# A change to a kernel

A Trainium2 kernel in Tile for eight cores. Each change is traced through the code before it is run; then its result is given, and at the end why.

## The inputs

From the reference program:

~~~python
D_MODEL = 2048
BATCH = 1
SEQ = 128
DEPTH = 2
DEC_BATCH = 1
DEC_SEQ = 128
PAST_LEN = 128
GRID_W = 64
A_WIDTH = 1024
A_HEADS = 8
A_DK = A_WIDTH // A_HEADS
A_DV = A_WIDTH // A_HEADS
B_WIDTH = 1024
B_GROUPS = 4
B_CHUNK = 128
C_GROUPS = 4
SCAN_CHUNK = 64
D_FF = 5632
CONV_W = 3
N_HGRN_LAYERS = (DEPTH + 1) // 2
IN_WIDTH_0 = 5 * A_WIDTH + 2 * B_WIDTH
IN_SPLITS = (A_WIDTH, 2 * A_WIDTH, 3 * A_WIDTH, 4 * A_WIDTH, 5 * A_WIDTH, 5 * A_WIDTH + B_WIDTH)
EPS = 1e-6
kernel_name = 'hybrid_hgrn2_gmlp_fnet_convffn_diffusion_step'
_first_inputs = setup_float32
_narrow_inputs = setup_float32
~~~

The reference program's inputs, by name, type and shape, before any split over the cores:

~~~text
x_prompt: bfloat16 [1, 128, 2048]
x_sample: bfloat16 [1, 128, 2048]
state_l0_hgrn: bfloat16 [1, 2, 8, 128, 128]
c: bfloat16 [1, 2048]
c_ctx: bfloat16 [2048]
mod_w_0: bfloat16 [2048, 12288]
mod_b_0: bfloat16 [12288]
norm1_0: bfloat16 [2048]
w_in_0: bfloat16 [2048, 7168]
hgrn_lb: bfloat16 [2, 2, 1024]
hgrn_gnorm_0: bfloat16 [128]
gmlp_vnorm_0: bfloat16 [1024]
gmlp_ws_0: bfloat16 [4, 128, 128]
gmlp_bs_0: bfloat16 [4, 128]
w_out_0: bfloat16 [2048, 2048]
norm2_0: bfloat16 [2048]
ffn_up_0: bfloat16 [2048, 11264]
ffn_conv_w_0: bfloat16 [3, 11264]
ffn_conv_b_0: bfloat16 [11264]
ffn_down_0: bfloat16 [5632, 2048]
mod_w_1: bfloat16 [2048, 12288]
mod_b_1: bfloat16 [12288]
norm1_1: bfloat16 [2048]
w_out_1: bfloat16 [2048, 2048]
norm2_1: bfloat16 [2048]
ffn_up_1: bfloat16 [2048, 11264]
ffn_conv_w_1: bfloat16 [3, 11264]
ffn_conv_b_1: bfloat16 [11264]
ffn_down_1: bfloat16 [5632, 2048]
final_norm: bfloat16 [2048]
~~~

## The kernel

This version passes the check below.

~~~python
import numpy as np
import ml_dtypes
from concourse import mybir
import concourse.bass as bass
BF = mybir.dt.bfloat16
F = mybir.dt.float32
U16 = mybir.dt.uint16
AF = mybir.ActivationFunctionType
ALU = mybir.AluOpType
EPS = 1e-6
GROUPS = [list(range(8))]
def input_shard_spec():
    return {}
def _tables():
    f = np.arange(512, dtype=np.float64)
    ang = 2 * np.pi * np.outer(f, f) / 512.0
    cc, ss = np.cos(ang) / 16.0, np.sin(ang) / 16.0
    dd = np.stack([np.concatenate([cc[:, h * 256:(h + 1) * 256], ss[:, h * 256:(h + 1) * 256]], axis=1) for h in range(2)])
    n = np.arange(128, dtype=np.float64)
    an = 2 * np.pi * np.outer(n, n) / 128.0
    sq = np.concatenate([np.cos(an) / 16.0, -np.sin(an) / 16.0], axis=1)
    j = np.arange(128)[:, None] % 64
    i = np.arange(64)[None, :]
    mf = (j <= i).astype(np.float32)
    mb = (j >= i).astype(np.float32)
    pm = np.zeros((8, 8), np.float32)
    for r in range(8):
        pm[r, (r // 2) * 2:(r // 2) * 2 + 2] = 1.0
    b = ml_dtypes.bfloat16
    return dd.astype(b), np.concatenate([sq, np.eye(128), mf, mb], axis=1).astype(b), pm
def kernel(tc, ins, outs):
    nc = tc.nc
    v, s, g, pe, sp = nc.vector, nc.scalar, nc.gpsimd, nc.tensor, nc.sync
    dft_np, const_np, pm_np = _tables()
    dft_d = nc.inline_tensor(dft_np, "dft_tab")
    const_d = nc.inline_tensor(const_np, "const_tab")
    pm_d = nc.inline_tensor(pm_np, "pair_tab")
    W2 = 4
    pid = sp.partition_id()
    vpid = v.partition_id()
    spid = s.partition_id()
    NG = 4
    from contextlib import ExitStack
    with ExitStack() as st:
        cp = st.enter_context(tc.sbuf_pool(name="cp", bufs=1))
        wp = st.enter_context(tc.sbuf_pool(name="wp", bufs=10))
        k1 = st.enter_context(tc.sbuf_pool(name="k1", bufs=1))
        kr = st.enter_context(tc.sbuf_pool(name="kr", bufs=2))
        pa = st.enter_context(tc.psum_pool(name="pa", bufs=4))
        pb = st.enter_context(tc.psum_pool(name="pb", bufs=4))
        sa = st.enter_context(ExitStack())
        ka = sa.enter_context(tc.sbuf_pool(name="ka", bufs=1))
        kp = sa.enter_context(tc.sbuf_pool(name="kpa", bufs=2))
        hist, wp2, wcnt = [], [], [0]
        def throttle(ins, n):
            hist.append((ins, n))
            room, j = 1200000, len(hist) - 1
            while j >= 0 and room >= hist[j][1]:
                room -= hist[j][1]
                j -= 1
            if j >= 0:
                tc.add_manual_dep(ins.ins, hist[j][0].ins.name, mybir.DependencyInfo(mybir.DependencyClass.Sync, mybir.DependencyReason.DATA), reason="dma depth")
        def wtile():
            wcnt[0] += 1
            if wcnt[0] > 20 and (wcnt[0] - 21) % 14 < 4:
                return wp2[0].tile([128, 4096], BF, name="v", tag="v")
            return wp.tile([128, 4096], BF, name="w", tag="w")
        def psA():
            return pa.tile([128, 512], F, name="acc", tag="acc")
        def psS():
            return pb.tile([128, 512], F, name="sm", tag="sm")
        def psT():
            return pb.tile([128, 1024], BF, name="smt", tag="sm")
        def bc_mid(ap, n):
            return ap.unsqueeze(1).to_broadcast([ap.shape[0], n, ap.shape[1]])
        ones = cp.tile([128, 1], BF, name="ones")
        v.memset(ones[:], 1.0)
        onesb = cp.tile([128, 128], BF, name="onesb")
        v.memset(onesb[:], 1.0)
        onesf = cp.tile([128, 128], F, name="onesf")
        v.memset(onesf[:], 1.0)
        mhalf = cp.tile([128, 1], F, name="mhalf")
        v.memset(mhalf[:], -0.5)
        identf = cp.tile([128, 128], F, name="identf")
        rst = cp.tile([128, 4, 33], F, name="rst")
        v.memset(rst[:], 0.0)
        v.memset(rst[:, :, 0:1], 1.0)
        fx = [ka.tile([128, 2, 4, 33], F, name=f"fx{t}") for t in range(2)]
        for t in range(2):
            v.memset(fx[t][:, 0, :, 32:33], 0.0)
            v.memset(fx[t][:, 1, :, 0:1], 0.0)
        rowsE = cp.tile([128, 128], BF, name="rowsE")
        rowsA = cp.tile([128, 128], BF, name="rowsA")
        rowsB = cp.tile([128, 128], BF, name="rowsB")
        g.memset(rowsE[:], 0.0)
        g.memset(rowsA[:], 0.0)
        g.memset(rowsB[:], 0.0)
        sct = [cp.tile([128, 2, 64], BF, name=f"sct{t}") for t in range(2)]
        vz = [cp.tile([128, 2, 128], BF, name=f"vz{t}") for t in range(2)]
        msg = [ka.tile([128, 8, 128], BF, name=f"msg{t}") for t in range(2)]
        for t in range(2):
            g.memset(msg[t][:], 0.0)
            g.memset(sct[t][:], 0.0)
            g.memset(vz[t][:], 0.0)
        wd5 = cp.tile([128, 2048], BF, name="wd5")
        g.memset(wd5[64:128, :], 0.0)
        act_ = [cp.tile([128, 6, 128], BF, name=f"act{t}") for t in range(2)]
        for t in range(2):
            g.memset(act_[t][64:128, 5, :], 0.0)
        small = []
        def load(out, in_):
            throttle(sp.dma_start(out=out, in_=in_), 2 * int(np.prod(out.shape)))
            if small:
                o, i = small.pop(0)
                sp.dma_start(out=o, in_=i)
        craw = cp.tile([128, 2, 16], BF, name="craw")
        sp.dma_start(out=craw[:, 0, :], in_=ins["c_ctx"][:].rearrange("(p k) -> p k", k=16))
        sp.dma_start(out=craw[:, 1, :], in_=ins["c"][0, :].rearrange("(p k) -> p k", k=16))
        xin = [ins["x_prompt"][0], ins["x_sample"][0]]
        xo = [cp.tile([128, 256], BF, name=f"xo{t}") for t in range(2)]
        for t in range(2):
            sp.dma_start(out=xo[t][:], in_=xin[t][:, bass.ds(pid * 256, 256)])
        consts = cp.tile([128, 512], BF, name="consts")
        sp.dma_start(out=consts[:], in_=const_d[:, :])
        v.tensor_copy(identf[:], consts[:, 256:384])
        seqC, seqS = consts[:, 0:128], consts[:, 128:256]
        ident = consts[:, 256:384]
        modw = [ins["mod_w_0"], ins["mod_w_1"]]
        def load_mod(l, j):
            w = wtile()
            wv = w[:].rearrange("p (k c) -> p k c", c=256)
            src = modw[l][:, bass.ds(pid * 256 + j * 2048, 256)].rearrange("(p k) c -> p k c", k=16)
            for h in range(NG):
                n = 16 // NG
                load(wv[:, n * h:n * h + n, :], src[:, n * h:n * h + n, :])
            return wv
        wm_sc = load_mod(0, 1)
        sp.dma_start(out=rowsE[0:12, :], in_=ins["mod_b_0"][:].rearrange("(j c) -> j c", j=6)[:, bass.ds(pid * 256, 256)].rearrange("j (a c) -> j a c", a=2))
        sp.dma_start(out=rowsE[12:14, :], in_=ins["norm1_0"][bass.ds(pid * 256, 256)].rearrange("(a c) -> a c", a=2))
        wm_sh = load_mod(0, 0)
        def row(tile, r0, src, n):
            small.append((tile[r0:r0 + n, :], src))
        row(rowsA, 34, ins["hgrn_lb"][:, :, bass.ds(pid * 128, 128)], 4)
        row(rowsA, 38, ins["hgrn_gnorm_0"][:].unsqueeze(0), 1)
        row(rowsA, 39, ins["gmlp_vnorm_0"][bass.ds(pid * 128, 128)].unsqueeze(0), 1)
        wsr = cp.tile([128, 128], BF, name="wsr")
        small.append((wsr[:], ins["gmlp_ws_0"][bass.ds(pid // 2, 1), :, :].rearrange("a p q -> (a p) q")))
        bsB = cp.tile([128, 128], BF, name="bsB")
        small.append((bsB[:], ins["gmlp_bs_0"][bass.ds(pid // 2, 1), :].to_broadcast([128, 128])))
        pm = cp.tile([128, 8], F, name="pm")
        small.append((pm[:], pm_d[bass.ds(pid, 1), :].to_broadcast([128, 8])))
        st0 = cp.tile([128, 2, 128], BF, name="st0")
        small.append((st0[:], ins["state_l0_hgrn"][0, :, bass.ds(pid, 1), :, :].rearrange("d a k v -> k (d a) v")))
        for i, nm in enumerate(["norm2_0", "norm1_1", "norm2_1", "final_norm"]):
            row(rowsA, 26 + 2 * i, ins[nm][bass.ds(pid * 256, 256)].rearrange("(a c) -> a c", a=2), 2)
        row(rowsA, 12, ins["mod_b_1"][:].rearrange("(j c) -> j c", j=6)[:, bass.ds(pid * 256, 256)].rearrange("j (a c) -> j a c", a=2), 12)
        for l in range(2):
            cw, cb = ins[f"ffn_conv_w_{l}"], ins[f"ffn_conv_b_{l}"]
            b0 = 44 * l
            for h in range(2):
                o = 5632 * h
                row(rowsB, b0 + 15 * h, cw[:, bass.ds(pid * 704 + o, 640)].rearrange("t (i c) -> t i c", c=128), 15)
                row(rowsB, b0 + 33 + 5 * h, cb[bass.ds(pid * 704 + o, 640)].rearrange("(i c) -> i c", c=128), 5)
                small.append((rowsB[b0 + 30:b0 + 33, 64 * h:64 * h + 64], cw[:, bass.ds(pid * 704 + o + 640, 64)]))
                small.append((rowsB[b0 + 43:b0 + 44, 64 * h:64 * h + 64], cb[bass.ds(pid * 704 + o + 640, 64)].unsqueeze(0)))
        vdst = [k1.tile([128, 8, 1], F, name=f"vdst{t}") for t in range(2)]
        adst = [[k1.tile([128, 2080], BF, name=f"adst{t}{i}") for i in range(3)] for t in range(2)]
        stdst = k1.tile([128, 8, 256], BF, name="stdst")
        allo = [stdst[:]] + [x[:] for x in vdst + adst[0] + adst[1]]
        cc = st.enter_context(tc.collective(replica_groups=GROUPS, shared_outs=allo, sems=29))
        semi = [0]
        def slots(tile, n):
            return tile[:, 0:8 * n].rearrange("p (r f) -> p r f", f=n)
        def bcast(dst, src, repeat=None, rearrange=None):
            sem = cc.sems[semi[0]]
            semi[0] += 1
            inc = cc.remote_dma_broadcast_einops(dst, src, remote_sem=sem, repeat=repeat, rearrange=rearrange)
            cc.wait_inc(sem, inc, acquire=[dst])
        def rsqrt(out, in_, scale):
            v.tensor_scalar(out, in_, scale, EPS, op0=ALU.mult, op1=ALU.add)
            g.tensor_tensor(out, out, mhalf[:], op=ALU.pow)
        sc = cp.tile([128, 2, 16], BF, name="sc")
        s.activation(sc[:], craw[:], AF.Silu)
        def columns(rt, nm):
            p = psT()
            pe.transpose(p[:, 0:128], rt[:], ident)
            c = cp.tile([128, 128], F, name=nm)
            v.tensor_copy(c[:], p[:, 0:128])
            return c
        colE = columns(rowsE, "colE")
        modv = [cp.tile([128, 12, 2], F, name=f"modv{l}") for l in range(2)]
        svec = [[cp.tile([128, 2, 2], F, name=f"svec{l}{i}") for i in range(2)] for l in range(2)]
        pay = [[[cp.tile([128, 260], BF, name=f"pay{t}{l}{i}") for i in range(2)] for l in range(2)] for t in range(2)]
        def mod_mm(l, j, wv):
            p = psS()
            for ct in range(2):
                for k in range(16):
                    pe.matmul(p[:, 2 * ct:2 * ct + 2], wv[:, k, ct * 128:(ct + 1) * 128], sc[:, :, k], start=k == 0, stop=k == 15)
            mb = colE[:, 2 * j:2 * j + 2] if l == 0 else colA[:, 12 + 2 * j:14 + 2 * j]
            mv = modv[l][:, 2 * j:2 * j + 2, :]
            v.tensor_tensor(mv, p[:, 0:4].rearrange("p (a b) -> p a b", b=2), mb.unsqueeze(2).to_broadcast([128, 2, 2]), op=ALU.add)
            if j in (1, 4):
                i = j // 4
                nw = colE[:, 12:14] if l + i == 0 else colA[:, 24 + 4 * l + 2 * i:26 + 4 * l + 2 * i]
                v.scalar_tensor_tensor(svec[l][i][:], mv, 1.0, nw.unsqueeze(2).to_broadcast([128, 2, 2]), op0=ALU.add, op1=ALU.mult)
            if j in (0, 3):
                for t in range(2):
                    v.tensor_copy(pay[t][l][j // 3][:, 0:258].rearrange("p (a b) -> p a b", b=129)[:, :, 128], mv[:, :, t])
        mod_mm(0, 1, wm_sc)
        mod_mm(0, 0, wm_sh)
        def residual(l, j, t, p, x, xn=None, cts=(0, 1)):
            if xn is None:
                xn = kr.tile([128, 2, 128], F, name="xr", tag=f"xr{t}", bufs=2)
            for ct in cts:
                v.scalar_tensor_tensor(xn[:, ct, :], p[:, ct * 128:(ct + 1) * 128], modv[l][:, 2 * j + ct, t:t + 1], x[:, ct, :], op0=ALU.mult, op1=ALU.add)
            return xn
        def squares(x, sqx=None, cts=(0, 1)):
            if sqx is None:
                sqx = kr.tile([128, 2, 128], BF, name="sqx", tag="sqx", bufs=3)
            s.activation(sqx[:, cts[0]:cts[-1] + 1, :], x[:, cts[0]:cts[-1] + 1, :], AF.Square)
            return sqx
        def send_ss(sqx, out):
            pss = psS()
            for ct in range(2):
                pe.matmul(pss[:, 0:1], sqx[:, ct, :], ones[:], start=ct == 0, stop=ct == 1)
            v.tensor_copy(out[:, 0:1], pss[:, 0:1])
            v.tensor_tensor(out[:, 1:2], pss[:, 0:1], out[:, 0:1], op=ALU.subtract)
        def payload(l, i, t, x, sqx=None, cts=(0, 1)):
            pl = pay[t][l][i]
            sqx = squares(x, sqx, cts)
            for ct in cts:
                v.tensor_scalar(pl[:, ct * 129:ct * 129 + 128], x[:, ct, :], svec[l][i][:, ct, t:t + 1], None, op0=ALU.mult)
            return sqx
        def send(l, i, t, sqx, dst):
            pl = pay[t][l][i]
            send_ss(sqx, pl[:, 258:260])
            bcast(slots(dst, 260), pl[:], repeat="R p f -> S p R f")
        def row_scale(dst, n):
            rq = kr.tile([128, 1], F, name="rq", tag="rq")
            v.reduce_sum(rq[:], slots(dst, n)[:, :, n - 2:n], axis=mybir.AxisListType.XY)
            rsqrt(rq[:], rq[:], 1.0 / 2048)
            return rq
        def hx_tile(dst, k, n=129):
            return slots(dst, 260)[:, k // 2, (k % 2) * 129:(k % 2) * 129 + n]
        def scales(dst):
            rq = row_scale(dst, 260)
            dg = kr.tile([128, 128], F, name="dg", tag="dg")
            v.tensor_scalar(dg[:], identf[:], rq[:], None, op0=ALU.mult)
            pr = psS()
            pe.matmul(pr[:, 0:128], onesf[:], dg[:], start=True, stop=True)
            rb = kr.tile([128, 128], F, name="rb", tag="rb")
            s.copy(rb[:], pr[:, 0:128])
            return rb
        x0T = []
        for t in range(2):
            p = psT()
            for k in range(2):
                pe.transpose(p[:, k * 128:(k + 1) * 128], xo[t][:, k * 128:(k + 1) * 128], ident)
            x0 = cp.tile([128, 2, 128], F, name=f"x0T{t}")
            v.tensor_copy(x0[:].rearrange("p a b -> p (a b)"), p[:, 0:256])
            x0T.append(x0)
        for t in range(2):
            send(0, 0, t, payload(0, 0, t, x0T[t]), adst[t][1])
        def load_wo(l):
            w = wtile()
            wv = w[:].rearrange("p (k c) -> p k c", c=256)
            src = ins[f"w_out_{l}"][:, bass.ds(pid * 256, 256)].rearrange("(k p) c -> p k c", p=128)
            for h in range(NG):
                n = 16 // NG
                load(wv[:, n * h:n * h + n, :], src[:, n * h:n * h + n, :])
            return wv
        def load_up(l):
            up = ins[f"ffn_up_{l}"]
            wA = []
            for h in range(2):
                w = wtile()
                wv = w[:].rearrange("p (k c) -> p k c", c=256)
                src = up[:, bass.ds(pid * 704 + 5632 * h, 256)].rearrange("(k p) c -> p k c", p=128)
                for q_ in range(NG):
                    n = 16 // NG
                    load(wv[:, n * q_:n * q_ + n, :], src[:, n * q_:n * q_ + n, :])
                wA.append(wv)
            wB = []
            for q_ in range(4):
                w = wtile()
                wv = w[:, 0:3584].rearrange("p (k h c) -> p k h c", h=2, c=448)
                for h in range(2):
                    src = up[:, bass.ds(pid * 704 + 5632 * h + 256, 448)].rearrange("(k p) c -> p k c", p=128)
                    for z in range(2):
                        load(wv[:, 2 * z:2 * z + 2, h, :], src[:, 4 * q_ + 2 * z:4 * q_ + 2 * z + 2, :])
                wB.append(wv)
            return wA, wB
        win = ins["w_in_0"]
        wblk = []
        for o, n in ((0, 2), (2, 2)):
            w = wtile()
            wv = w[:].rearrange("p (k c) -> p k c", c=256)
            src = win[:, bass.ds(pid * 896 + o * 128, 256)].rearrange("(k p) c -> p k c", p=128)
            for h in range(NG):
                m = 16 // NG
                load(wv[:, m * h:m * h + m, :], src[:, m * h:m * h + m, :])
            for i in range(2):
                wblk.append([wv[:, k, i * 128:(i + 1) * 128] for k in range(16)])
        wc = []
        src = win[:, bass.ds(pid * 896 + 512, 384)].rearrange("(k p) c -> p k c", p=128)
        for q_ in range(2):
            w = wtile()
            wv = w[:, 0:3072].rearrange("p (k c) -> p k c", c=384)
            for h in range(2):
                load(wv[:, 4 * h:4 * h + 4, :], src[:, 8 * q_ + 4 * h:8 * q_ + 4 * h + 4, :])
            wc.append(wv)
        for i in range(3):
            wblk.append([wc[k // 8][:, k % 8, i * 128:(i + 1) * 128] for k in range(16)])
        rcv = [slots(adst[t][2], 128) for t in range(2)]
        mixw = [load_mod(0, j) for j in (2, 4, 3)] + [load_wo(0)]
        wts0 = load_up(0)
        E_ = mybir.EngineType
        st.enter_context(tc.manual_schedule(engines={E_.PE, E_.DVE, E_.Activation, E_.Pool}))
        rbs = [None, None]
        def evac(t, grp, p):
            rb = rbs[t]
            n = len(grp)
            pv = p[:, 0:129 * n].rearrange("p (i c) -> p i c", c=129)
            wsh = kp.tile([128, 3], F, name="wsh", tag="wsh")
            v.tensor_copy(wsh[:, 0:n], pv[:, :, 128])
            pu = kp.tile([128, 3, 128], F, name="pu", tag="pu")
            v.tensor_tensor(pu[:, 0:n, :], pv[:, :, 0:128], bc_mid(rb[:], n), op=ALU.mult)
            for j, i in enumerate(grp):
                if j == 0 or (t == 0 and j == 1 and n == 3):
                    v.tensor_scalar(msg[t][:, bass.ds((vpid * 7 + i) % 8, 1), :], pu[:, j:j + 1, :], wsh[:, j:j + 1], None, op0=ALU.add)
                else:
                    s.activation(msg[t][:, bass.ds((spid * 7 + i) % 8, 1), :], pu[:, j:j + 1, :], AF.Identity, bias=wsh[:, j:j + 1])
        def small_vectors():
            colA = columns(rowsA, "colA")
            p = psT()
            pe.transpose(p[:, 0:128], wsr[:], ident)
            wsT = cp.tile([128, 128], BF, name="wsT")
            v.tensor_copy(wsT[:], p[:, 0:128])
            lb4 = colA[:, 34:38].rearrange("p (d l) -> p d l", l=2)
            lbd = cp.tile([128, 2], F, name="lbd")
            v.tensor_tensor(lbd[:].unsqueeze(2), lb4[:, :, 0:1], lb4[:, :, 1:2], op=ALU.subtract)
            s.activation(lbd[:], lbd[:], AF.Tanh, scale=0.5)
            lb = [cp.tile([128, 2], F, name=f"lb{i}") for i in range(3)]
            v.tensor_scalar(lb[0][:], lbd[:], -0.25, 0.25, op0=ALU.mult, op1=ALU.add)
            v.tensor_scalar(lb[1][:], lbd[:], 0.25, 0.75, op0=ALU.mult, op1=ALU.add)
            v.tensor_scalar(lb[2][:], lbd[:], 0.25, -0.25, op0=ALU.mult, op1=ALU.add)
            gn5 = cp.tile([128, 2], F, name="gn5")
            v.tensor_scalar(gn5[:, 0:1], colA[:, 38:39], float(128 ** -0.5), None, op0=ALU.mult)
            v.tensor_scalar(gn5[:, 1:2], colA[:, 39:40], 0.5, None, op0=ALU.mult)
            return colA, wsT, lb, gn5
        for gi, grp in enumerate(((0, 1), (2, 3), (4, 5, 6))):
            pt_ = [psA(), psA()]
            for ch in range(4):
                for t in range(2):
                    for j, i in enumerate(grp):
                        for k in range(4 * ch, 4 * ch + 4):
                            pe.matmul(pt_[t][:, j * 129:(j + 1) * 129], wblk[i][k], hx_tile(adst[t][1], k), start=k == 0 and j == 0, stop=k == 15 and j == len(grp) - 1)
                if gi == 0 and ch >= 2:
                    rbs[ch - 2] = scales(adst[ch - 2][1])
            if gi == 1:
                colA, wsT, (lbo, lbt, lbn), gn5 = small_vectors()
            for t in range(2):
                evac(t, grp, pt_[t])
                if gi == 2:
                    bcast(rcv[t], msg[t][:].rearrange("p s c -> p (s c)"), rearrange="R p (S c) -> S p R c")
        def typ(t, b, pr):
            return rcv[t][:, bass.ds((pr + (b + 1)) // 8 + b, 1), :]
        def sub(tile, off, dims):
            a = tile[:]
            return bass.AP(tensor=a.tensor, offset=a.offset + off, ap=[list(a.ap[0])] + dims)
        def cut_(tile, off, ds, cs):
            return sub(tile, off, [[ds, 2], [cs, 2], [1, 32]])
        first = (0, 1)
        abt, fsb_ = [None, None], [None]
        def gla(t):
            FX = fx[t]
            E = kp.tile([128, 2, 128], F, name="E", tag="E")
            for i, b in enumerate((1, 2)):
                s.activation(E[:, i:i + 1, :], typ(t, b, spid), AF.Tanh, scale=0.5)
            iv = kp.tile([128, 2, 128], BF, name="iv", tag="iv")
            for i, b in enumerate((3, 6)):
                v.tensor_copy(iv[:, i:i + 1, :], typ(t, b, vpid))
            psc = psA()
            v.memset(psc[:, 0:128], 0.0)
            pv = psT()
            for i in range(2):
                pe.transpose(pv[:, i * 128:(i + 1) * 128], iv[:, i, :], ident)
            KK = kp.tile([128, 2, 128], F, name="KK", tag="KK")
            for d in range(2):
                v.tensor_scalar(sub(FX, d * 66, [[33, 2], [133, 2], [1, 32]]), E[:, d, :].rearrange("p (c h t) -> p c h t", h=2, c=2), lbo[:, d:d + 1], lbt[:, d:d + 1], op0=ALU.mult, op1=ALU.add)
            xg = kp.tile([128, 2, 128], F, name="xg", tag="xg")
            s.copy(xg[:, 0, :], pv[:, 128:256])
            s.copy(xg[:, 1:2, :], typ(t, 5, spid))
            x2 = kp.tile([128, 2, 128], F, name="x2", tag="x2")
            s.activation(x2[:], xg[:], AF.Square)
            s.activation(x2[:], x2[:], AF.Identity, scale=0.044715, bias=onesf[:, 0:1])
            g.tensor_tensor(x2[:], x2[:], xg[:], op=ALU.mult)
            for d in range(2):
                s.activation(KK[:, d, :], E[:, d, :], AF.Identity, scale=lbn[:, d:d + 1], bias=lbo[:, d:d + 1])
            q = kp.tile([128, 128], F, name="q", tag="q")
            s.activation(q[:].unsqueeze(1), typ(t, 0, spid), AF.Silu)
            s.activation(x2[:], x2[:], AF.Tanh, scale=0.7978845608028654)
            yield
            H = kp.tile([128, 2, 4, 33], F, name="H", tag="H")
            rs_ = rst[:].rearrange("p a b -> p (a b)")
            v.tensor_tensor_scan(sub(H, 132, [[1, 132]]), sub(FX, 132, [[1, 132]]), rs_, 0.0, op0=ALU.mult, op1=ALU.add)
            v.tensor_tensor_scan(sub(H, 131, [[-1, 132]]), sub(FX, 131, [[-1, 132]]), rs_, 0.0, op0=ALU.mult, op1=ALU.add)
            R = kp.tile([128, 2, 4, 33], F, name="R", tag="R")
            v.tensor_scalar(R[:], H[:], 1e-37, None, op0=ALU.max)
            K = kp.tile([128, 2, 128], BF, name="K", tag="K")
            Q = kp.tile([128, 2, 128], BF, name="Q", tag="Q")
            yield
            v.reciprocal(cut_(R, 133, -67, 33), cut_(R, 133, -67, 33))
            v.tensor_tensor(cut_(K, 0, 160, 64), cut_(H, 1, 197, 33), cut_(KK, 0, 160, 64), op=ALU.mult)
            v.tensor_tensor(cut_(K, 32, 96, 64), cut_(R, 133, -67, 33), cut_(KK, 32, 96, 64), op=ALU.mult)
            pk = psT()
            for d in range(2):
                pe.transpose(pk[:, d * 128:(d + 1) * 128], K[:, d, :], ident)
            gl = kp.tile([128, 2, 128], F, name="gl", tag="gl")
            v.scalar_tensor_tensor(gl[:], x2[:], 1.0, xg[:], op0=ALU.add, op1=ALU.mult)
            V = vz[t]
            for c in range(2):
                s.copy(V[64 * c:64 * c + 64, c, :], pv[64 * c:64 * c + 64, 0:128])
            KT = kp.tile([128, 2, 128], BF, name="KT", tag="KT")
            s.copy(KT[:].rearrange("p a b -> p (a b)"), pk[:, 0:256])
            vss = kp.tile([128, 1], F, name="vss", tag="vss")
            vj = kp.tile([128, 128], F, name="vj", tag="vj")
            s.activation(vj[:], gl[:, 0, :], AF.Square, accum_out=vss[:])
            bcast(vdst[t][:], vss[:], repeat="R p f -> S p R f")
            yield
            v.tensor_tensor(cut_(Q, 32, 96, 64), cut_(H, 133, -67, 33), cut_(q, 32, -32, 64), op=ALU.mult)
            v.reciprocal(cut_(R, 1, 197, 33), cut_(R, 1, 197, 33))
            v.tensor_tensor(cut_(Q, 0, 160, 64), cut_(R, 1, 197, 33), cut_(q, 0, 32, 64), op=ALU.mult)
            SC1 = kp.tile([128, 2, 2], F, name="SC1", tag="SC1")
            v.tensor_tensor(SC1[:].rearrange("p a b -> p (a b)"), H[:, 0, :, 0], H[:, 1, :, 32], op=ALU.mult)
            b2 = kp.tile([128, 2, 2], F, name="b2", tag="b2")
            v.tensor_tensor(b2[:, 0, :], sub(H, 164, [[-65, 2]]), sub(H, 33, [[197, 2]]), op=ALU.mult)
            def dec(i, d, c):
                if i == 1:
                    return SC1[:, d, c:c + 1]
                return H[:, 0, 2 * d + c, 0:1] if (i == 0) == (d == 0) else H[:, 1, 2 * d + c, 32:33]
            sq1 = kp.tile([128, 2, 128], BF, name="sq1", tag="sq1")
            sq0 = kp.tile([128, 2, 128], BF, name="sq0", tag="sq0")
            sx = kp.tile([128, 2, 128], BF, name="sx", tag="sx")
            if t == 1:
                v.tensor_tensor(b2[:, 1, :], sub(SC1, 0, [[3, 2]]), sub(H, 33, [[197, 2]]), op=ALU.mult)
                for d in range(2):
                    v.tensor_scalar(sq0[:, d, :], st0[:, d, :], dec(0, d, first[d]), None, op0=ALU.mult)
                    v.tensor_scalar(sx[:, d, :], st0[:, d, :], b2[:, 1, d:d + 1], None, op0=ALU.mult)
            yield
            pkv = psA()
            kvr = pkv[:].rearrange("p (d c x) -> p d c x", d=2, c=2)
            for d in range(2):
                if t == 1:
                    pe.matmul(kvr[:, d, first[d], :], KT[:, d, :], V[:, first[d], :], start=True, stop=True)
                else:
                    pe.matmul(kvr[:, d, :, :], KT[:, d, :], V[:], start=True, stop=True)
            for d in range(2):
                for c in range(2):
                    for hf in range(2):
                        j0 = 64 * c + 32 * hf
                        full = hf == d
                        i0 = 0 if full else 32 * hf
                        n = 64 if full else 32
                        pe.matmul(psc[j0:j0 + 32, 64 * d + i0:64 * d + i0 + n], K[:, d, j0:j0 + 32], Q[:, d, 64 * c + i0:64 * c + i0 + n], start=True, stop=True, tile_position=(0, j0))
            for d in range(2):
                if t == 0:
                    v.tensor_scalar(sq1[:, d, :], kvr[:, d, first[d], :], b2[:, 0, d:d + 1], None, op0=ALU.mult)
                else:
                    v.scalar_tensor_tensor(sq1[:, d, :], kvr[:, d, first[d], :], b2[:, 0, d:d + 1], sx[:, d, :], op0=ALU.mult, op1=ALU.add)
            v.copy_predicated(sct[t][:].rearrange("p d i -> p (d i)"), consts[:, 384:512].bitcast(U16), psc[:, 0:128])
            sg = kp.tile([128, 128], F, name="sg", tag="sg")
            s.activation(sg[:].unsqueeze(1), typ(t, 4, spid), AF.Silu)
            yield
            po = psA()
            for c in range(2):
                r_ = slice(64 * c, 64 * c + 64)
                mm = [(V[:, c, :], sct[t][:, d, :]) for d in range(2)]
                for d in range(2):
                    if c != first[d]:
                        mm.append((sq1[:, d, :], Q[:, d, r_]))
                    elif t == 1:
                        mm.append((sq0[:, d, :], Q[:, d, r_]))
                for n_, (lw, rw) in enumerate(mm):
                    pe.matmul(po[:, r_], lw, rw, start=n_ == 0, stop=n_ == len(mm) - 1)
            sqo = kp.tile([128, 128], BF, name="sqo", tag="sqo")
            s.activation(sqo[:], po[:, 0:128], AF.Square)
            prs = psS()
            pe.matmul(prs[:, 0:1], sqo[:], ones[:], start=True, stop=True)
            to = kp.tile([128, 128], F, name="to", tag="to")
            v.scalar_tensor_tensor(to[:], po[:, 0:128], gn5[:, 0:1], sg[:], op0=ALU.mult, op1=ALU.mult)
            yield
            vs2 = kp.tile([128, 1], F, name="vs2", tag="vs2")
            v8 = kp.tile([128, 8], F, name="v8", tag="v8")
            v.scalar_tensor_tensor(v8[:], vdst[t][:].rearrange("p a b -> p (a b)"), 1.0, pm[:], op0=ALU.mult, op1=ALU.mult, accum_out=vs2[:])
            rsqrt(vs2[:], vs2[:], 1.0 / 1024)
            ro = kp.tile([128, 1], F, name="ro", tag="ro")
            v.tensor_scalar(ro[:], prs[:, 0:1], 1.0 / 128 / 128, EPS, op0=ALU.mult, op1=ALU.add)
            g.tensor_tensor(ro[:], ro[:], mhalf[:], op=ALU.pow)
            yield
            vn = kp.tile([128, 128], BF, name="vn", tag="vn")
            v.tensor_scalar(vn[:], gl[:, 0, :], vs2[:], None, op0=ALU.mult)
            pm_ = psS()
            pe.matmul(pm_[:, 0:128], vn[:], wsT[:], start=True, stop=True)
            do = kp.tile([128, 128], F, name="do", tag="do")
            v.tensor_scalar(do[:], identf[:], ro[:], None, op0=ALU.mult)
            rs = psS()
            pe.matmul(rs[:, 0:128], onesf[:], do[:], start=True, stop=True)
            yield
            ab = k1.tile([128, 2, 128], BF, name=f"ab{t}")
            mx = kp.tile([128, 128], F, name="mx", tag="mx")
            v.scalar_tensor_tensor(mx[:], pm_[:, 0:128], gn5[:, 1:2], bsB[:], op0=ALU.mult, op1=ALU.add)
            v.scalar_tensor_tensor(ab[:, 1, :], mx[:], 0.5, gl[:, 1, :], op0=ALU.mult, op1=ALU.mult)
            v.tensor_tensor(ab[:, 0, :], to[:], rs[:, 0:128], op=ALU.mult)
            bcast(slots(adst[t][0], 256), ab[:].rearrange("p a b -> p (a b)"), repeat="R p f -> S p R f")
            if t == 0:
                yield
                fs = kp.tile([128, 2, 128], F, name="fs", tag="fs", bufs=1)
                fsb = k1.tile([128, 2, 128], BF, name="fsb")
                sd = kp.tile([128, 2], F, name="sd", tag="sd")
                for d in range(2):
                    c0, c1 = first[d], 1 - first[d]
                    v.tensor_tensor(sd[:, d:d + 1], dec(2, d, c0), dec(1, d, c1), op=ALU.mult)
                    v.tensor_scalar(fs[:, d, :], kvr[:, d, c0, :], sd[:, d:d + 1], None, op0=ALU.mult)
                    v.scalar_tensor_tensor(fsb[:, d, :], kvr[:, d, c1, :], dec(2, d, c1), fs[:, d, :], op0=ALU.mult, op1=ALU.add)
                fsb_[0] = fsb
        def ag_tile(dst, k):
            return slots(dst, 256)[:, k // 2, (k % 2) * 128:(k % 2) * 128 + 128]
        def out_proj(l, t, wv, dst):
            p = psS()
            for ct in range(2):
                for k in range(16):
                    wk = (k % 2) * 8 + k // 2 if l == 0 else k
                    pe.matmul(p[:, ct * 128:(ct + 1) * 128], wv[:, wk, ct * 128:(ct + 1) * 128], ag_tile(dst, k), start=k == 0, stop=k == 15)
            return p
        def load_down(l):
            dn = ins[f"ffn_down_{l}"]
            wd = []
            for i in range(3):
                if i < 2:
                    w = wtile()
                    wv = w[:].rearrange("p (k c) -> p k c", c=2048)
                else:
                    w = wtile()
                    wv = w[:, 0:2048].unsqueeze(1)
                for k in range(2 if i < 2 else 1):
                    kk = 2 * i + k
                    load(wv[:, k, :], dn[bass.ds(pid * 704 + kk * 128, 128), :])
                    wd.append(wv[:, k, :])
            load(wd5[0:64, :], dn[bass.ds(pid * 704 + 640, 64), :])
            wd.append(wd5[:])
            return wd
        def up_steps(l, t, wts, dst):
            wA, wB = wts
            act = act_[t]
            base = 44 * l
            r = 1 if t == 0 else 2
            T = 128 // r
            ps_ = {}
            def lhs(half, tile, k):
                if tile < 2:
                    return wA[half][:, k, tile * 128:(tile + 1) * 128]
                return wB[k // 4][:, k % 4, half, (tile - 2) * 128:(tile - 1) * 128]
            def col(kind, half, tile):
                if tile == 5:
                    c = base + (30 + kind if kind < 3 else 43)
                else:
                    c = base + (15 * half + kind * 5 + tile if kind < 3 else 33 + 5 * half + tile)
                return colB[:, c:c + 1]
            def groups(gi):
                return [(0, gi), (1, gi)] + ([(2, 5)] if gi == 0 else [])
            def step(gi):
                grp = groups(gi)
                p = ps_[gi] = psA()
                for i, (half, tile) in enumerate(grp):
                    for k in range(16):
                        if half == 2:
                            for h in range(2):
                                pe.matmul(p[64 * h:64 * h + 64, i * 129:(i + 1) * 129], wB[k // 4][:, k % 4, h, 384:448], hx_tile(dst, k), start=k == 0, stop=k == 15)
                        else:
                            pe.matmul(p[:, i * 129:(i + 1) * 129], lhs(half, tile, k), hx_tile(dst, k), start=k == 0, stop=k == 15)
            def scale():
                ps_["rb"] = scales(dst)
            def evac(gi):
                grp = groups(gi)
                n = len(grp)
                p = ps_[gi]
                cv = kp.tile([128, 3, 128], F, name="cv", tag="cv", bufs=3)
                pv = p[:, 0:129 * n].rearrange("p (i c) -> p i c", c=129)
                wsh = kp.tile([128, 3], F, name="wsh", tag="wsh")
                pu = kp.tile([128, 3, 128], F, name="pu", tag="puF", bufs=3)
                for a, b in ((0, 1), (1, 2)) if gi == 4 else ((0, n),):
                    v.tensor_copy(wsh[:, a:b], pv[:, a:b, 128])
                    v.tensor_tensor(pu[:, a:b, :], pv[:, a:b, 0:128], bc_mid(ps_["rb"][:], b - a), op=ALU.mult)
                    for i in range(a, b):
                        s.activation(pu[:, i, :], pu[:, i, :], AF.Identity, bias=wsh[:, i:i + 1])
                        half, tile = grp[i]
                        s.activation(cv[:, i, :], pu[:, i, :], AF.Identity, scale=col(1, half, tile), bias=col(3, half, tile))
                ps_[gi] = (grp, pu, cv)
            def taps(gi):
                grp, pu, cv = ps_[gi]
                n = len(grp)
                for tap in (0, 2):
                    for i, (half, tile) in enumerate(grp):
                        ur = pu[:, i, :].rearrange("p (r t) -> p r t", r=r)
                        orr = cv[:, i, :].rearrange("p (r t) -> p r t", r=r)
                        if tap == 0:
                            v.scalar_tensor_tensor(orr[:, :, 1:T], ur[:, :, 0:T - 1], col(0, half, tile), orr[:, :, 1:T], op0=ALU.mult, op1=ALU.add)
                        else:
                            v.scalar_tensor_tensor(orr[:, :, 0:T - 1], ur[:, :, 1:T], col(2, half, tile), orr[:, :, 0:T - 1], op0=ALU.mult, op1=ALU.add)
                ps_[gi] = parts = [(128, cv[:, 0, :], cv[:, 1, :], act[:, gi, :])]
                if n == 3:
                    vm = kp.tile([64, 128], F, name="vm", tag="vm")
                    v.tensor_copy(vm[:], cv[64:128, 2, :])
                    parts.append((64, cv[0:64, 2, :], vm[:], act[0:64, 5, :]))
                for z, (np_, gt, vl, o) in enumerate(parts):
                    e = kp.tile([128, 128], F, name="e", tag="e", bufs=3)
                    s.activation(e[0:np_, :], gt, AF.Silu)
                    parts[z] = (np_, e, vl, o)
            def mults(gi):
                for np_, e, vl, o in ps_[gi]:
                    v.tensor_tensor(o, e[0:np_, :], vl, op=ALU.mult)
            def pipe(gi):
                if gi < 5:
                    evac(gi)
                if gi >= 2:
                    mults(gi - 2)
                if gi >= 1:
                    taps(gi - 1)
                if gi == 5:
                    mults(4)
            return act, [lambda gi=gi: step(gi) for gi in range(5)], [lambda gi=gi: pipe(gi) for gi in range(6)], scale
        def half(dst, h, n=128):
            return dst[:, 1024 * h:1024 * h + 8 * n].rearrange("p (r f) -> p r f", f=n)
        def down_steps(l, t, wd, act, dst):
            part = k1.tile([128, 2048], BF, name="part", tag=f"part{t}")
            ps_ = {}
            def step(i):
                if i == 0:
                    for b in range(4):
                        ps_[b] = psA()
                for b in range(4):
                    w = wd[i].rearrange("p (s h c) -> p h s c", h=2, c=128)[:, b // 2, 4 * (b % 2):4 * (b % 2) + 4, :]
                    pe.matmul(ps_[b][:], act[:, i, :], w, start=i == 0, stop=i == 4)
            def evac():
                for b in range(4):
                    if b % 2:
                        v.tensor_copy(part[:, 512 * b:512 * b + 512], ps_[b][:])
                        h = b // 2
                        bcast(half(dst, h), part[:, 1024 * h:1024 * h + 1024], rearrange="R p (S c) -> S p R c")
                    else:
                        s.copy(part[:, 512 * b:512 * b + 512], ps_[b][:])
            return [lambda i=i: step(i) for i in (0, 5, 1, 2, 3, 4)], evac
        def ffn_sum(l, t, dst, x, xn, h):
            p = psS()
            for R in range(8):
                pe.matmul(p[:, 128 * h:128 * h + 128], half(dst, h)[:, R, :], ident, start=R == 0, stop=R == 7)
            return residual(l, 5, t, p, x, xn, (h,))
        def fourier_a(t, src):
            hg = kp.tile([128, 2, 2, 129], BF, name="hg", tag="hg")
            v.tensor_copy(hg[:].rearrange("p a b c -> p a (b c)"), slots(src, 260)[:, bass.ds(vpid // 2 * 2, 2), 0:258])
            rq = row_scale(src, 260)
            py = psS()
            for k in range(4):
                pe.matmul(py[:], hg[:, k // 2, k % 2, 0:128], dft[:, k, :], start=k == 0, stop=k == 3)
            pz = psS()
            for ct in range(2):
                for k in range(4):
                    pe.matmul(pz[:, ct:ct + 1], dft[:, k, ct * 128:(ct + 1) * 128], hg[:, k // 2, k % 2, 128:129], start=k == 0, stop=k == 3)
            sz = kp.tile([128, 2], F, name="sz", tag="sz")
            v.tensor_scalar(sz[:], pz[:, 0:2], 8.0, None, op0=ALU.mult)
            y = kp.tile([128, 512], BF, name="y", tag="y")
            s.activation(y[:], py[:], AF.Identity, scale=rq[:])
            return y, sz
        def fourier_b(t, y, sz, dst):
            pf = psS()
            for ct in range(2):
                pe.matmul(pf[:, ct * 128:(ct + 1) * 128], y[:, ct * 128:(ct + 1) * 128], seqC, start=True, stop=False)
                pe.matmul(pf[:, ct * 128:(ct + 1) * 128], y[:, 256 + ct * 128:256 + (ct + 1) * 128], seqS, start=False, stop=True)
            ft = kp.tile([128, 2, 128], BF, name="ft", tag="ft")
            pfv = pf[:, 0:256].rearrange("p (a b) -> p a b", b=128)
            v.tensor_copy(ft[:], pfv)
            v.tensor_tensor(ft[:, :, 0], pfv[:, :, 0], sz[:], op=ALU.add)
            bcast(slots(dst, 256), ft[:].rearrange("p a b -> p (a b)"), repeat="R p f -> S p R f")
        def last(t):
            src, dst = adst[t][0], adst[t][1]
            xo_, sx_, xg, xf, pt = [None], [None], [], [], []
            def l1(h):
                xo_[0] = ffn_sum(1, t, src, x[t], xo_[0], h)
                sx_[0] = squares(xo_[0], sx_[0], (h,))
                xf.append(kp.tile([128, 128], BF, name="xf", tag=f"xf{t}"))
                v.tensor_scalar(xf[h][:], xo_[0][:, h, :], colA[:, 32 + h:33 + h], None, op0=ALU.mult)
            def l2(h):
                xg.append(kp.tile([128, 128 + 2 * h], BF, name="xgo", tag=f"xgo{h}"))
                pt = psT()
                pe.transpose(pt[:, 0:128], xf[h][:], ident)
                v.tensor_copy(xg[h][:, 0:128], pt[:, 0:128])
                if h:
                    send_ss(sx_[0], xg[1][:, 128:130])
                bcast(half(dst, h, 128 + 2 * h), xg[h][:], repeat="R p f -> S p R f")
            def l3():
                rq = kr.tile([128, 1], F, name="rq", tag="rq")
                v.reduce_sum(rq[:], half(dst, 1, 130)[:, :, 128:130], axis=mybir.AxisListType.XY)
                rsqrt(rq[:], rq[:], 1.0 / 2048)
                yo = k1.tile([128, 8, 2, 128], BF, name="yo", tag=f"part{t}")
                for q_ in range(2):
                    r4 = slice(4 * q_, 4 * q_ + 4)
                    for h in range(2):
                        v.tensor_scalar(yo[:, r4, h, :], half(dst, h, 128 + 2 * h)[:, r4, 0:128], rq[:], None, op0=ALU.mult)
                    sp.dma_start(out=outs[t][0, :, 1024 * q_:1024 * q_ + 1024], in_=yo[:, r4, :, :].rearrange("p a b c -> p (a b c)"))
            return lambda: l1(0), lambda: l1(1), lambda: l2(0), lambda: l2(1), l3
        x = [None, None]
        tmp = {}
        gs = [gla(0), gla(1)]
        def out1(t):
            tmp[t] = out_proj(0, t, mixw[3], adst[t][0])
        def out1b(t):
            x[t] = residual(0, 2, t, tmp[t], x0T[t])
            tmp[t] = payload(0, 1, t, x[t])
        def out2(t):
            send(0, 1, t, tmp[t], adst[t][1])
        def mixers(order):
            for a in order:
                if a in mixj:
                    mod_mm(0, a, mixj[a])
                else:
                    next(gs[a - 10], None)
        mixj = {2: mixw[0], 4: mixw[1], 3: mixw[2]}
        mixers((2, 4, 10, 3, 10, 10, 10, 11, 10, 11, 10, 10, 11, 10, 10, 11, 11, 11, 11))
        out1(0)
        mixers((11,))
        out1b(0)
        out2(0)
        mixers((11, 10))
        sa.close()
        k1 = st.enter_context(tc.sbuf_pool(name="kb", bufs=1, reuse_waits="tile"))
        kp = st.enter_context(tc.sbuf_pool(name="kpb", bufs=2, reuse_waits="tile"))
        wp2.append(st.enter_context(tc.sbuf_pool(name="wp2", bufs=W2, reuse_waits="tile")))
        while small:
            o, i = small.pop(0)
            sp.dma_start(out=o, in_=i)
        colB = columns(rowsB, "colB")
        def run(steps):
            for f_ in steps:
                f_()
        wd0 = load_down(0)
        w05 = load_mod(0, 5)
        m1 = {}
        m1[1] = load_mod(1, 1)
        m1[0] = load_mod(1, 0)
        dft = k1.tile([128, 4, 512], BF, name="dft")
        load(dft[:], dft_d[bass.ds(pid % 2, 1), :, :].rearrange("a (k p) f -> p (a k) f", p=128))
        m1[2] = load_mod(1, 2)
        wo1 = load_wo(1)
        m1[4] = load_mod(1, 4)
        m1[3] = load_mod(1, 3)
        def chain(t):
            a, b, c = adst[t][0], adst[t][1], adst[t][2]
            xn = [None]
            def c1(h):
                xn[0] = ffn_sum(0, t, c, x[t], xn[0], h)
                tmp[t] = payload(1, 0, t, xn[0], tmp[t] if h else None, (h,))
                if h:
                    x[t] = xn[0]
            def c2():
                send(1, 0, t, tmp[t], a)
            def c3():
                tmp[t] = fourier_a(t, a)
            def c4():
                fourier_b(t, *tmp[t], b)
            def c5():
                x[t] = residual(1, 2, t, out_proj(1, t, wo1, b), x[t])
                tmp[t] = payload(1, 1, t, x[t])
            def c6():
                send(1, 1, t, tmp[t], c)
            return lambda: c1(0), lambda: c1(1), c2, c3, c4, c5, c6
        def m(j):
            return lambda: mod_mm(1, j, m1[j])
        def states():
            bcast(stdst[:], fsb_[0][:].rearrange("p a b -> p (a b)"), repeat="R p f -> S p R f")
        def store_states():
            for d in range(2):
                sp.dma_start(out=outs[2][0, d].rearrange("r k v -> k r v"), in_=stdst[:].rearrange("p r (d v) -> p r d v", d=2)[:, :, d, :])
        ap, uP, eP, sP = up_steps(0, 0, wts0, adst[0][1])
        as_, uS, eS, sS = up_steps(0, 1, wts0, adst[1][1])
        dP, fP = down_steps(0, 0, wd0, ap, adst[0][2])
        dS, fS = down_steps(0, 1, wd0, as_, adst[1][2])
        c = chain(0)
        run([uP[0], sP, lambda: out1(1), lambda: out1b(1), eP[0], uP[1], lambda: out2(1), eP[1], uP[2], eP[2], uP[3], eP[3], uP[4], eP[4],
             dP[0], dP[1], dP[2], dP[3], eP[5], dP[4], dP[5], fP, lambda: mod_mm(0, 5, w05), m(1)])
        run([c[0], c[1], m(0), c[2], uS[0], sS, c[3], eS[0], m(2), c[4], uS[1], eS[1], uS[2], eS[2], m(4), c[5], m(3), c[6],
             uS[3], eS[3], uS[4], eS[4], dS[0], dS[1], dS[2], dS[3], eS[5], dS[4], dS[5], fS])
        wts1 = load_up(1)
        wd1 = load_down(1)
        w15 = load_mod(1, 5)
        ap, uP, eP, sP = up_steps(1, 0, wts1, adst[0][2])
        as_, uS, eS, sS = up_steps(1, 1, wts1, adst[1][2])
        dP, fP = down_steps(1, 0, wd1, ap, adst[0][0])
        dS, fS = down_steps(1, 1, wd1, as_, adst[1][0])
        c = chain(1)
        f0, f1 = last(0), last(1)
        run([uP[0], sP, c[0], c[1], eP[0], uP[1], c[2], eP[1], uP[2], eP[2], uP[3], eP[3], c[3], c[4], uP[4], eP[4], states,
             dP[0], dP[1], c[5], dP[2], dP[3], eP[5], dP[4], c[6], dP[5], fP, lambda: mod_mm(1, 5, w15),
             uS[0], sS, f0[0], f0[1], eS[0], uS[1], f0[2], f0[3], eS[1], uS[2], eS[2], uS[3], eS[3], uS[4], eS[4],
             dS[0], dS[1], dS[2], dS[3], eS[5], dS[4], dS[5], fS, f0[4], f1[0], f1[1], f1[2], f1[3]])
        store_states()
        f1[4]()
~~~

## The check

Each version is built for the chip and then run in the instruction-level simulator with its race detector on. The run must end, and the outputs must be finite and agree with the reference within bounds. A version can fail by a data race, a semaphore race, a deadlock, NaN or inf, wrong values, a read of memory that it has not written, or a refusal by the build. The simulator fills memory that was never written with NaN and refuses most reads of bytes that still belong to an earlier tile. Tile gives a tile its slot at its first write; tiles of one tag take their slots in the order in which the code first writes them, while other ready work may be reordered; a deadlock over slots is found when the kernel is built.

## Change 1, to the kernel above

~~~diff
--- before.py
+++ after.py
@@ -568,7 +568,7 @@
                     c = base + (15 * half + kind * 5 + tile if kind < 3 else 33 + 5 * half + tile)
                 return colB[:, c:c + 1]
             def groups(gi):
-                return [(0, gi), (1, gi)] + ([(2, 5)] if gi == 0 else [])
+                return [(0, gi), (1, gi)] + ([(2, 5)] if gi == 2 else [])
             def step(gi):
                 grp = groups(gi)
                 p = ps_[gi] = psA()
@@ -650,7 +650,7 @@
                         bcast(half(dst, h), part[:, 1024 * h:1024 * h + 1024], rearrange="R p (S c) -> S p R c")
                     else:
                         s.copy(part[:, 512 * b:512 * b + 512], ps_[b][:])
-            return [lambda i=i: step(i) for i in (0, 5, 1, 2, 3, 4)], evac
+            return [lambda i=i: step(i) for i in (0, 1, 2, 5, 3, 4)], evac
         def ffn_sum(l, t, dst, x, xn, h):
             p = psS()
             for R in range(8):
~~~

### Trace

1. Hunk 1, `groups(gi)`: the third entry `(2, 5)` moves from gi 0 to gi 2. It touches the psA bank of steps 0 and 2, and tiles `cv`, `pu`, `wsh`, `vm`, `e`, `act[0:64, 5, :]`. Hunk 2, `down_steps`: step order goes from 0,5,1,2,3,4 to 0,1,2,5,3,4. It touches four psA banks, `wd5` and `act[:, 5, :]`. Both hunks serve t = 0 and 1 in both layers. No tag, shape or semaphore is added.

2. Is act block 5 written before down step 5 reads it? `pipe(gi)` runs `evac(gi)`, `mults(gi - 2)`, `taps(gi - 1)`. With (2, 5) in group 2: evac in pipe 2, taps in pipe 3, and `mults(2)` in pipe 4 writes `act[:, 2, :]` and `act[0:64, 5, :]`. The lists hold `eP[4]` before `dP[0]`, and step 5 is now `dP[3]`. Blocks 0, 1, 2 and 5 are therefore written before `dP[0..3]`. Blocks 3 and 4 come from `eP[5]`, ahead of `dP[4]` and `dP[5]`. The S lists have the same shape. Rows 64:128 of block 5 are zeroed once by `g.memset(act_[t][64:128, 5, :], 0.0)`.

3. Does the accumulation still open and close correctly? `start=i == 0, stop=i == 4`: step 0 is first and step 4 last, per bank. The Trainium skill's PSUM page has the first matmul clear the bits over the bank and the later ones add; each of the four banks holds one such group. Step 5 adds in the middle, so only fp32 rounding order changes.

4. Group 2 in PSUM: columns are 3 × 129 = 387 floats, below the 512 of a bank. Column group 0 finishes all 16 k before column group 1 starts, so a later start clears no live group. For half 2, h = 0 writes partitions 0-63 and h = 1 writes 64-127. Their starts interleave at k = 0, but the PSUM page bounds a clear to the written quadrants, 0-1 and 2-3, which are disjoint. Group 0 now uses only 258 columns, and `pv = p[:, 0:129 * n]` with n = 2 reads just those.

5. Do any code paths assume three entries in group 0? `evac` takes `((0, n),)` unless gi == 4; gi 2 gives (0, 3), and gi 4 still has two entries. `taps` tests `n == 3`, not gi. `col` chooses its column by tile 5, not by group. `lhs` is bypassed for half 2. All indices follow.

6. Can slots deadlock, with engine order fixed by the manual schedule? The `e` tag has 3 slots. First writes run gi0, gi1, gi2a, gi2b, gi3, gi4. The fourth, gi2b in pipe 3, needs gi0's slot, freed by `mults(0)` in pipe 2. The fifth, in pipe 4, needs gi1's, freed in pipe 3. The sixth, in pipe 5, needs gi2a's, freed by `mults(2)` in pipe 4. `cv` and `puF` hold at most gi, gi-1 and gi-2, three slots, as `cv` of gi-3 was last read in the preceding pipe. `vm` is one per pass with 2 slots, read by `mults(2)`. Every release precedes the need on the same trace, and P's `eP[5]` precedes S's `eS[0]`.

7. Weights: tile 5 reads `wB[...][:, k % 4, h, 384:448]`, loaded whole by `load_up` and still needed through gi 4. Its first need moves later, which is harmless. `wd5` is one tile shared by both layers. Layer 1's `load(wd5[0:64, :], ...)` is written after layer 0's `dS[3]`, so Tile orders that write after the read. Nothing before `dS[3]` depends on that load, hence no cycle.

8. Could a peer overwrite `adst[0][1]`, read by layer 0's up steps, too early? `c4` broadcasts into it, but needs `c2`'s data from every core, which needs every core's `part`. `part` needs all down steps, including step 5, hence all up steps. The last up read is still gi 4. This chain closes it.

9. Operand rules: `e[0:64]` and `vm` both start at partition 0, so the VectorE page's warning about two SBUF inputs starting in different quadrants is not met. The `vm` copy has a single input at partition 64, as its lines are unchanged.

10. No fault is found. The riskiest access is down step 5 reading block 5, now made two groups later; `mults(gi - 2)` inside `eP[4]`, ahead of `dP[0]`, closes it. The two hunks match each other, and the forecast is a pass.

Verdict before the run: it passes the check (chance of passing: 95 in 100).

### Result

The version passed the check.

## Why change 1 passed

A near version read memory that it had not written, or went out of bounds:

~~~text
concourse.bass_interp.WorkerFailure: Worker process crashed during simulation: 1 (exit code 1), 2 (exit code 1), 3 (exit code 1), 4 (exit code 1), 5 (exit code 1), 6 (exit code 1), 7 (exit code 1), 8 (exit code 1)
Worker 1 raised RuntimeError: Attempt to read data for sbuf tensor act0_162 (id: 24) accessed memory that's partially uninitialized
(The other workers' errors are in this exception's `raised`, and on stderr.)
~~~

From that version to this one:

~~~diff
--- before.py
+++ after.py
@@ -569,5 +569,5 @@
                 return colB[:, c:c + 1]
             def groups(gi):
-                return [(0, gi), (1, gi)] + ([(2, 5)] if gi == 3 else [])
+                return [(0, gi), (1, gi)] + ([(2, 5)] if gi == 2 else [])
             def step(gi):
                 grp = groups(gi)
~~~

The tightest place is block 5 of `act`. In `down_steps` step 5 uses all 128 partitions of `act[:, 5, :]`. At the start only `g.memset(act_[t][64:128, 5, :], 0.0)` has filled it, so rows 0:64 wait for `mults` of the group holding `(2, 5)`.

`pipe(gi)` calls `mults(gi - 2)`, and `pipe(5)` also calls `mults(4)`. With `if gi == 2`, rows 0:64 are written by `mults(2)` in `eP[4]`, ahead of `dP[0]`. Step 5 stands fourth, as `dP[3]`, so it reads finished data.

The near version differs only in `if gi == 3`. There `mults(3)` runs in `eP[5]`, and the list reads `dP[2], dP[3], eP[5]`: step 5 comes one entry before its writer. Tile takes dependencies from the order in which the code writes accesses, so a read ahead of its write gets no wait on it. The message names `act0_162` as "partially uninitialized", which fits zeroed rows 64:128 and unwritten rows 0:64. It does not name the instruction; likely it is layer 0's `dP[3]` matmul.

So the rule, from the code: the group holding `(2, 5)` must have its `mults` in a pipe written before step 5. Group 2 meets it. By the printed lists it would also meet it under the old order, with step 5 as `dP[1]` (not run).

The trace in hindsight. The forecast was right. Step 2 decided it: it placed `mults(2)` in pipe 4, ahead of `dP[0]`, and put blocks 3 and 4 in `eP[5]`. The same count for group 3 gives the near version's failure at `dP[3]`.

Recounted: 3 × 129 = 387 and 2 × 129 = 258 columns; six first writes of `e` per pass over 3 slots, each slot freed in an earlier pipe.

The run settles the slot question of step 6, when the kernel is built, and, in the simulator, the overwrite question of step 8. It does not settle the chip. No step rested on left-out lines.

To carry over. When work is moved to a later group of a software pipeline whose last stage runs two calls behind, find the pipe call that writes the result and check that it stands before the first reader in the run list, for that exact group index.
